# A change to a kernel

A Trainium2 kernel in Tile. Each change is traced through the code before it is run; then its result is given, and at the end why.

## The inputs

From the reference program:

~~~python
D_MODEL = 1024
BATCH = 1
SEQ = 512
DEPTH = 1
ATTN_HEADS = D_MODEL // 256
ATTN_HEAD_DIM = 64
ATTN_V_DIM = 2 * ATTN_HEAD_DIM
ATTN_QK_WIDTH = ATTN_HEADS * 2 * ATTN_HEAD_DIM
ATTN_V_WIDTH = ATTN_HEADS * ATTN_V_DIM
Q_BLOCK = 128
NEG_INF = -1e30
REL_BUCKETS = 32
REL_MAX_DISTANCE = 128
SSM_GROUP_CH = 16
SSM_WIDTH = D_MODEL // 2
SSM_GROUPS = SSM_WIDTH // SSM_GROUP_CH
SSM_STATE = 64
SSM_DT_MIN = 1e-3
SSM_DT_MAX = 1e-1
SSM_EIG_MAX_RE = -1e-4
N_BRANCHES = 2
SPLIT_Q = ATTN_QK_WIDTH
SPLIT_K = SPLIT_Q + ATTN_QK_WIDTH
SPLIT_V = SPLIT_K + ATTN_V_WIDTH
SPLIT_U = SPLIT_V + SSM_WIDTH
IN_WIDTH = SPLIT_U + N_BRANCHES * D_MODEL
MOE_GROUPS = 4
MOE_EXPERTS_PER_GROUP = 8
MOE_EXPERTS = MOE_GROUPS * MOE_EXPERTS_PER_GROUP
MOE_TOP_K = 2
MOE_D_FF = D_MODEL // 2
MOE_BLOCK = 256
NORM_EPS = 1e-6
SUBLN_EPS = 1e-5
kernel_name = 'hybrid_diffattn_s5_hiermoe_block'
~~~

The reference program's inputs, by name, type and shape:

~~~text
x: float32 [1, 512, 1024]
c: float32 [1, 1024]
w_ada: float32 [1, 1024, 6144]
b_ada: float32 [1, 6144]
norm1_g: float32 [1, 1024]
w_in: float32 [1, 1024, 4096]
rel_bias: float32 [32, 4]
lambda_q1: float32 [1, 64]
lambda_k1: float32 [1, 64]
lambda_q2: float32 [1, 64]
lambda_k2: float32 [1, 64]
subln_g: float32 [1, 128]
ssm_lambda_re: float32 [1, 32, 64]
ssm_lambda_im: float32 [1, 32, 64]
ssm_log_step: float32 [1, 32]
ssm_b_re: float32 [1, 32, 64, 16]
ssm_b_im: float32 [1, 32, 64, 16]
ssm_c_re: float32 [1, 32, 16, 64]
ssm_c_im: float32 [1, 32, 16, 64]
ssm_d: float32 [1, 32, 16]
w_glu: float32 [1, 512, 1024]
w_proj_attn: float32 [1, 512, 1024]
w_proj_ssm: float32 [1, 512, 1024]
w_out: float32 [1, 1024, 1024]
norm2_g: float32 [1, 1024]
w_router_group: float32 [1, 1024, 4]
b_router_group: float32 [1, 4]
w_router_expert: float32 [1, 4, 1024, 8]
b_router_expert: float32 [1, 4, 8]
w_expert_in: float32 [1, 32, 1024, 1024]
w_expert_out: float32 [1, 32, 512, 1024]
final_g: float32 [1024]
~~~

## The kernel

This version passes the check below. Parts that the changes do not touch are left out, as marked.

~~~python
import math
from contextlib import ExitStack
import concourse.bass as bass
import concourse.tile as tile
from concourse import mybir
from concourse._compat import with_exitstack
F32 = mybir.dt.float32
F32R = mybir.dt.float32r
BF16 = mybir.dt.bfloat16
I32 = mybir.dt.int32
AF = mybir.ActivationFunctionType
OP = mybir.AluOpType
AX = mybir.AxisListType
PSUM = bass.MemoryType.PSUM
DRAM = bass.MemoryType.DRAM
T, D = 512, 1024
KC = D // 128
NT = T // 128
NE = 32
CAP = 64
H = 4
NST = 16
MAGIC = 12582912.0
TWO_PI = 2.0 * math.pi
# ... lines 25 to 28 left out
LAMBDA_INIT = 0.8 - 0.6 * math.exp(-0.3 * 0)
SUBLN_EPS = 1e-5
LN2_HI = 0.693359375
LN2_LO = math.log(2.0) - LN2_HI
NWS = 4
NWH = 4
RING = 16
COL = {"c": 0, "bada": 8, "g1": 24, "subg": 32, "lre": 33, "lim": 49, "ls": 65, "dsk": 81, "ident": 85, "sel": 213}
NCOL = 217
CST = {"iota": 0, "ustr": 512, "tri": 640, "tri4": 704, "i64": 720, "tok": 784}
NCST = 792
def _ap(t, off, pat):
    a = t[:] if not isinstance(t, bass.AP) else t
    return bass.AP(tensor=a.tensor, offset=a.offset + off, ap=pat)
@with_exitstack
def hybrid_block(ctx: ExitStack, tc: tile.TileContext, x, cols, cst, ada_a, ada_b, b_rows, bc_rows, lamv, relb,
                 onehot, units, rw, rb, bpad, cpad, w_ein, w_eout, out, dbg=None):
    nc = tc.nc
    V, S, G, TE = nc.vector, nc.scalar, nc.gpsimd, nc.tensor
    dbg = dbg or {}
    def dump(name, t):
        if name in dbg:
            nc.sync.dma_start(dbg[name], t)
    per = ctx.enter_context(tc.tile_pool(name="per", bufs=1))
    psum = ctx.enter_context(tc.tile_pool(name="psum", bufs=1, space=PSUM))
    dram = ctx.enter_context(tc.tile_pool(name="dram", bufs=1, space=DRAM))
    def bank(i, shape=(128, 512), name=None):
        return psum.tile(list(shape), F32, tag=f"b{i}", name=name or f"bank{i}")
    p1 = ExitStack()
    late = p1.enter_context(tc.tile_pool(name="late", bufs=1))
    early = p1.enter_context(tc.tile_pool(name="early", bufs=1))
    mid = p1.enter_context(tc.tile_pool(name="mid", bufs=1))
    def t1(tag, shape, dt=F32, name=None):
        pool = late if tag[:-1] == "tmp" else mid if tag[:-1] in ("BT", "CT", "sgA", "xs") else early
        return pool.tile(list(shape), dt, tag=tag, name=name or tag)
    def tt(o, a, b, op, eng=None):
        (eng or V).tensor_tensor(o, a, b, op=op)
    def ts(o, a, s1, op0, s2=None, op1=None, eng=None):
        (eng or V).tensor_scalar(o, a, s1, s2, op0=op0, **({"op1": op1} if op1 is not None else {}))
    def stt(o, a, s, b, op0, op1, **k):
        V.scalar_tensor_tensor(o, a, s, b, op0=op0, op1=op1, **k)
    def f32(a):
        return a.bitcast(F32)
    colt = per.tile([128, NCOL], F32, name="colt")
    nc.sync.dma_start(colt, cols)
    xs = [per.tile([128, D], F32, name=f"X{i}", tag=f"X{i}") for i in range(NT)]
    for i in range(NT):
        nc.sync.dma_start(xs[i], x[i * 128:(i + 1) * 128, :])
    cstt = per.tile([128, NCST], F32, name="cstt")
# ... lines 78 to 80 left out
    def col(name, n=1, off=0):
        return colt[:, COL[name] + off:COL[name] + off + n]
    def const(name, v, dt=F32, shape=(128, 1)):
        t = per.tile(list(shape), dt, name=name)
        V.memset(t, v)
        return t
    eps6 = const("eps6", 1e-6)
    halfpi = const("halfpi", math.pi / 2)
    NU = 52
    wu, wst = {}, {}
    def load(u):
        if u not in wst:
            if u < 48:
                wst[u] = late.tile([128, 1024], F32, tag="WS", bufs=NWS, name=f"ws{u}")
            else:
                wst[u] = per.tile([128, 1024], F32, tag=f"HH{u - 48}", name=f"ws{u}")
            nc.sync.dma_start(wst[u], units[u])
    def unit(u):
        if u in wu:
            return wu[u]
        load(u)
        st = wst[u]
        hi = mid.tile([128, 1024], F32R, tag="WH", bufs=NWH, name=f"wh{u}")
        lo = mid.tile([128, 1024], F32R, tag="WL", bufs=NWH, name=f"wl{u}")
        S.activation(hi, st, AF.Copy)
        tt(lo, st, f32(hi), OP.subtract)
        wu[u] = [(hi[:, 512 * q:512 * q + 512], lo[:, 512 * q:512 * q + 512]) for q in range(2)]
        return wu[u]
    def ahead(u):
        for v in range(u, min(u + 2, NU)):
            unit(v)
    def blk(b, n=1):
        if b % 8 == 0:
            ahead(b // 8)
        hi, lo = unit(b // 8)[(b % 8) // 4]
        o = 128 * (b % 4)
        return hi[:, o:o + 128 * n], lo[:, o:o + 128 * n]
    def mm3(o, w, xx, start, stop, w_first=True):
        wh, wl = w
        xh, xl = xx
        prs = ((wh, xh), (wh, xl), (wl, xh))
        for i, (a, b) in enumerate(prs):
            if not w_first:
                a, b = b, a
            TE.matmul(o, a, b, start=start and i == 0, stop=stop and i == 2)
    def mm3x(o, st, mv, start, stop):
        (sh, sl), (mh, ml) = st, mv
        for i, (a, b) in enumerate(((sh, mh), (sh, ml), (sl, mh))):
            TE.matmul(o, a, b, start=start and i == 0, stop=stop and i == 2)
    cact = early.tile([128, KC], F32, name="cact")
    S.activation(cact, col("c", 8), AF.Silu)
    c32 = early.tile([128, KC, 32], F32, name="c32")
    V.tensor_copy(c32, cact[:, :, None].to_broadcast([128, KC, 32]))
    def sl(t, i):
        return t[:, i]
    def pair(shape=(128, 2, 512), name="pair"):
        return psum.tile(list(shape), F32, tag="b23", name=name)
    def two(i, name):
        if i == 0:
            return [bank(0, name=name), bank(1, name=name)]
        t = pair(name=name)
        return [t[:, 0], t[:, 1]]
    prm = early.tile([128, 32, NST], F32, name="prm")
    names = ("lr", "st", "mag", "ang", "k", "r", "ar", "sn", "cs", "are", "aim", "fh", "fl", "f2h", "f2l", "den", "nr",
             "cor", "coi", "t0", "t1", "mag2", "a2r", "a2i", "er", "ei", "nei")
    P_ = {n: prm[:, i] for i, n in enumerate(names)}
    lre, lim, lst = col("lre", NST), col("lim", NST), col("ls", NST)
    ki = early.tile([128, NST], I32, name="ki")
    def exp_(o, v, k, r):
        ts(r, v, -87.0, OP.max, 88.0, OP.min)
        ts(k, r, 1.0 / math.log(2.0), OP.mult, MAGIC, OP.add)
        ts(k, k, -MAGIC, OP.add)
        stt(r, k, -LN2_HI, r, OP.mult, OP.add)
        stt(r, k, -LN2_LO, r, OP.mult, OP.add)
        ts(o, r, 1.0 / 5040, OP.mult)
        for f in (720, 120, 24, 6, 2, 1):
            stt(o, o, 1.0 / f, r, OP.add, OP.mult)
        ts(ki, k, 127.0, OP.add)
        ts(ki, ki, 23, OP.logical_shift_left)
        stt(o, o, 1.0, ki.bitcast(F32), OP.add, OP.mult)
    def params_a():
        p = P_
        ts(p["lr"], lre, -1e-4, OP.min)
        exp_(p["st"], lst, p["k"], p["t1"])
        tt(p["t0"], p["lr"], p["st"], OP.mult)
        exp_(p["mag"], p["t0"], p["k"], p["t1"])
        tt(p["ang"], lim, p["st"], OP.mult)
    def params_b():
        p = P_
        src = p["ang"]
        for _ in range(2):
# ... lines 172 to 176 left out
            src = p["r"]
        ts(p["r"], p["r"], 3.1415925, OP.min, -3.1415925, OP.max)
        stt(p["ar"], p["r"], -1.0, p["r"], OP.mult, OP.max)
        S.activation(p["sn"], p["r"], AF.Sin)
        S.activation(p["cs"], p["ar"], AF.Sin, bias=halfpi, scale=-1.0)
# ... lines 182 to 210 left out
    def w32(a):
        return a[:, :, None].to_broadcast([128, NST, 32])
    def v32(a):
        return a.rearrange("p (t h) -> p t h", h=32)
    def rsqrt(o, v, tmp):
        ts(o.bitcast(I32), v.bitcast(I32), -0.5, OP.mult, 1597463007.0, OP.add)
        for _ in range(3):
            stt(tmp, o, -0.5, v, OP.mult, OP.mult)
            tt(tmp, tmp, o, OP.mult)
            stt(o, tmp, 1.5, o, OP.add, OP.mult)
    st4 = per.tile([128, 4, NT], F32, name="st4")
# ... lines 222 to 224 left out
        S.activation(scr, xs[i], AF.Square, accum_out=st4[:, 0, i:i + 1])
# ... lines 226 to 232 left out
    tx = [late.tile([128, 512], F32, tag="mag", bufs=2, name="tx") for i in range(2)]
    BT = [t1(f"BT{i}", [128, 2, 4, 128], name=f"BT{i}") for i in range(2)]
    CT = [t1(f"CT{i}", [128, 2, NST, 32], name=f"CT{i}") for i in range(2)]
    G0 = early.tile([128, 4, 32], F32, name="G0")
    def cmul(o_re, o_im, a_re, a_im, b_re, b_im, tmp):
        tt(o_re, a_re, b_re, OP.mult)
        tt(tmp, a_im, b_im, OP.mult)
        tt(o_re, o_re, tmp, OP.subtract)
        tt(o_im, a_re, b_im, OP.mult)
        tt(tmp, a_im, b_re, OP.mult)
        tt(o_im, o_im, tmp, OP.add)
    def load_bc():
        nc.sync.dma_start(bp, bpad)
        nc.sync.dma_start(CT[0].rearrange("p r t h -> p r (t h)"), cpad)
    def setup_b():
        cmul(v32(bb[0]), v32(bb[1]), w32(P_["cor"]), w32(P_["coi"]), v32(bp[:, 0]), v32(bp[:, 1]), v32(tx[0]))
        cmul(v32(abb[0]), v32(abb[1]), w32(P_["are"]), w32(P_["aim"]), v32(bb[0]), v32(bb[1]), v32(tx[0]))
    def setup_t():
        for i, e in enumerate((bb, abb)):
            for ri in range(2):
                ps = bank(6, name="bt")
                for c in range(4):
                    TE.transpose(ps[:, c * 128:(c + 1) * 128], e[ri][:, c * 128:(c + 1) * 128], ident)
                S.copy(BT[i][:, ri].rearrange("p c s -> p (c s)"), ps)
    def setup_c():
# ... lines 258 to 260 left out
        ts(c0[:, 1], c0[:, 1], -1.0, OP.mult)
        ps = bank(6, (128, 4, 32), name="g0")
        for c in range(4):
            for j in range(4):
                for ri in range(2):
                    t_ = 4 * c + j
                    TE.matmul(ps[32 * j:32 * j + 32, c], bb[ri][:, 32 * t_:32 * t_ + 32], c0[:, ri, t_], start=ri == 0,
                              stop=ri == 1, skip_group_check=True)
        S.copy(G0, ps)
    cosT, sinT, magT = [None] * 4, [None] * 4, [None] * 4
    def bT(a, c):
        return a[:, 4 * c:4 * c + 4][:, :, None].to_broadcast([128, 4, 128])
    def table(c):
# ... lines 274 to 285 left out
        S.activation(sinT[c], ph, AF.Sin, scale=6.283185)
        stt(kk, ph, -1.0, ph, OP.mult, OP.max)
        S.activation(cosT[c], kk, AF.Sin, bias=halfpi, scale=-TWO_PI)
        s4 = slice(4 * c, 4 * c + 4)
        cmul(P_["er"][:, s4], P_["ei"][:, s4], P_["a2r"][:, s4], P_["a2i"][:, s4], cosT[c][:, :, 127], sinT[c][:, :, 127],
             P_["t0"][:, s4])
    hh = [per.tile([128, 2, T], F32R, tag=f"HH{k}", name=f"hh{k}") for k in range(4)]
    hl = [per.tile([128, 2, T], F32R, tag=f"HL{k}", name=f"hl{k}") for k in range(4)]
    def hT(k):
        return hh[k // 2][:, k % 2], hl[k // 2][:, k % 2]
    ADA_TAGS = [["sgA0", "sgA1", "xs0", "xs1"], [("k0", "k1"), ("k2", "k3"), ("v0", "v1"), ("v2", "v3")],
                [("q0", "q1"), ("q2", "q3"), ("cos2", "sin2"), ("cos3", "sin3")], ["sgA0", "sgA1", "xs0", "xs1"]]
    au = {}
    def load_ada(cc):
        for i in range(4):
            tg = ADA_TAGS[cc][i]
            src_ = ada_a[4 * cc + i]
            if isinstance(tg, str):
                a = t1(tg, [128, 4, 256], name=f"ada{cc}{i}")
                nc.sync.dma_start(a, src_)
                au[cc, i] = [a[:, k] for k in range(4)]
            else:
                au[cc, i] = []
                for h_ in range(2):
# ... lines 310 to 322 left out
    gsc = early.tile([128, 4, 2, 2], F32, name="gsc")
    def mod_quarter(cc):
        mv = bank(6, (128, 132), name="mv")
        for k in range(KC):
            for j in range(2):
                for piece in range(2):
                    o = 32 * (2 * j + piece)
                    TE.matmul(mv[o:o + 32, :128], c32[:, k], au[cc, 2 * piece + k // 4][k % 4][:, 128 * j:128 * j + 128],
                              start=k == 0, stop=k == KC - 1, skip_group_check=True)
        row = early.tile([128, 128], F32, tag="mrow", name="mrow")
        S.copy(row, mv[:, :128])
        cp = mv[:, 128:132]
        TE.matmul(cp, row, col("sel", 4), start=True, stop=True)
        g, s_ = gsc[:, cc, 0], gsc[:, cc, 1]
        tt(g, cp[:, 0:4:2], col("bada", 2, 2 * cc), OP.add)
# ... lines 338 to 340 left out
    def xpose_x(k):
        xTp[k] = bank(7, name="xT")
        for i in range(NT):
            TE.transpose(xTp[k][:, i * 128:(i + 1) * 128], xs[i][:, k * 128:(k + 1) * 128], ident)
    def make_h(k):
        g = gsc[:, k // 2, 0, k % 2:k % 2 + 1]
        s_ = gsc[:, k // 2, 1, k % 2:k % 2 + 1]
        hf = late.tile([128, T], F32, tag="hf", bufs=2, name="hf")
        S.activation(hT(k)[0], xTp[k], AF.Identity, scale=g, bias=s_)
        S.activation(hf, xTp[k], AF.Identity, scale=g, bias=s_)
        tt(hT(k)[1], hf, f32(hT(k)[0]), OP.subtract)
    acc = two(0, "acc0") + two(1, "acc2") + [bank(m, name=f"acc{m}") for m in (4, 5)]
    def group0(k):
        for m in range(6):
            mm3(acc[m], blk(6 * k + m), hT(k), k == 0, k == KC - 1)
# ... lines 356 to 373 left out
    for c in range(4):
        t = t1(f"u{c}", [128, T])
        S.copy(t, acc[c])
        uT.append(t)
    qT, kT, vt = [None] * 4, [None] * 4, [None] * 4
    def q_evac(h, ps):
        qT[h] = t1(f"q{h}", [128, T])
        S.activation(qT[h], ps, AF.Copy, scale=0.125)
    q_evac(0, acc[4])
    q_evac(1, acc[5])
    dump("u", uT[0])
    dump("q", qT[0])
    flip = [0]
    def abank(name="acc"):
        flip[0] ^= 1
        return bank(flip[0], name=name)
    def in_chunk(b0):
        ps = abank()
        for k in range(KC):
            mm3(ps, blk(b0 + k), hT(k), k == 0, k == KC - 1)
            tick()
        return ps
    def do_qk(m):
        ps = in_chunk(48 + 8 * m)
        if m < 2:
            q_evac(2 + m, ps)
        else:
            kT[m - 2] = t1(f"k{m - 2}", [128, T], name=f"kT{m - 2}")
            S.copy(kT[m - 2], ps)
    def do_v():
        ps = [bank(b, name="vps") for b in (0, 1, 5, 6)]
        for k in range(KC):
            xh, xl = hT(k)
            vw = blk(96 + 4 * k, 4)
            for i in range(NT):
                tk = slice(i * 128, (i + 1) * 128)
                mm3x(ps[i], (xh[:, tk], xl[:, tk]), vw, k == 0, k == KC - 1)
                tick()
        for i in range(NT):
            vt[i] = t1(f"v{i}", [128, T], name=f"vt{i}")
            S.copy(vt[i], ps[i])
    SGS = ["BT0", "BT1", "CT0", "CT1"]
    SGA = ["sgA0", "sgA1", "xs0", "xs1"]
    thA, thS = [None] * 4, [None] * 4
    def do_gate(br, m):
        lst_, tg = ((thA, SGA[m // 2]), (thS, SGS[m // 2]))[br]
        ps = in_chunk(128 + 64 * br + 8 * m)
        if m % 2 == 0:
            lst_[m // 2] = t1(tg, [128, 2, T], name=f"th{br}{m}")
        S.activation(lst_[m // 2][:, m % 2], ps, AF.Tanh, scale=0.5)
    ygh, ygl = [None] * 4, [None] * 4
    def sh4(a, jj):
        return a[:, 2 * jj:2 * jj + 2, None].to_broadcast([128, 2, 2, 128])
    def ssm_rotate(c, zz, jj):
        zr, zi = zz
        bu = pair((128, 2, 2, 256), "bu")
        for j2 in range(2):
            j = 2 * jj + j2
            u2 = uT[c][32 * j:32 * j + 32].rearrange("p (n two) -> p n two", two=2)
            for ri in range(2):
                for par in range(2):
                    TE.matmul(bu[:, j2, ri], BT[1 - par][32 * j:32 * j + 32, ri, c], u2[:, :, par], start=par == 0,
                              stop=par == 1)
        m12 = t1("tmp0", [128, 2, 2, 2, 128], name="m12")
        m34 = t1("tmp1", [128, 2, 2, 2, 128], name="m34")
        cs, sn = sh4(cosT[c], jj), sh4(sinT[c], jj)
        r4, i4 = (bu[:, :, ri].rearrange("p j (a b) -> p j a b", a=2) for ri in range(2))
        tt(m12[:, 0], r4, cs, OP.mult)
        tt(m12[:, 1], i4, sn, OP.mult)
        tt(m34[:, 0], i4, cs, OP.mult)
        tt(m34[:, 1], r4, sn, OP.mult)
        tt(zr[:, :, 2 * jj:2 * jj + 2].rearrange("p a j b -> p j a b"), m12[:, 0], m12[:, 1], OP.add)
        tt(zi[:, :, 2 * jj:2 * jj + 2].rearrange("p a j b -> p j a b"), m34[:, 0], m34[:, 1], OP.subtract)
    def ssm_mag(c):
        mg = late.tile([128, 4, 128], F32, tag="mag", bufs=2, name="mag")
        V.tensor_copy(mg, bT(P_["mag2"], c))
        V.memset(mg[:, :, 0:1], 0.0)
        return mg
    def ssm_scan(c, zz, mg, a):
        zr, zi = zz
        s4 = slice(4 * c, 4 * c + 4)
        er, ei = P_["er"][:, s4], P_["ei"][:, s4]
        mgf = mg.rearrange("p j b -> p (j b)")
        if a:
            it = early.tile([128, 4, 4], F32, tag="inj", bufs=2, name="inj")
            lr_, li_ = zr[:, 0, :, 127], zi[:, 0, :, 127]
            cmul(it[:, 0], it[:, 1], er, ei, lr_, li_, it[:, 2])
            tt(zr[:, 1, :, 0], zr[:, 1, :, 0], it[:, 0], OP.add)
            tt(zi[:, 1, :, 0], zi[:, 1, :, 0], it[:, 1], OP.add)
        for z in zz:
            v = z[:, a].rearrange("p j b -> p (j b)")
            V.tensor_tensor_scan(v, mgf, v, 0.0, op0=OP.mult, op1=OP.add)
    def ssm_back(c, zz, x_, jj):
        m12 = t1("tmp0", [128, 2, 2, 2, 128], name="m12")
        m34 = t1("tmp1", [128, 2, 2, 2, 128], name="m34")
        cs, sn = sh4(cosT[c], jj), sh4(sinT[c], jj)
        r4, i4 = (z[:, :, 2 * jj:2 * jj + 2].rearrange("p a j b -> p j a b") for z in zz)
        tt(m12[:, 0], r4, cs, OP.mult)
        tt(m12[:, 1], i4, sn, OP.mult)
        tt(m34[:, 0], i4, cs, OP.mult)
        tt(m34[:, 1], r4, sn, OP.mult)
        for o, m, op in ((x_[0], m12, OP.subtract), (x_[1], m34, OP.add)):
            tt(o[:, 2 * jj:2 * jj + 2, 1:257].rearrange("p j (a b) -> p j a b", a=2), m[:, 0], m[:, 1], op)
    def ssm_states():
        x_ = [t1(f"xs{i}", [128, 4, 257], name="xri"[0:1] + "ri"[i]) for i in range(2)]
        for t in x_:
            V.memset(t[:, :, 0:1], 0.0)
        return x_
    def ssm_y(c, x_):
        yp = bank(4, (128, 2, 256), "yp")
        for ri in range(2):
            for j in range(4):
                TE.matmul(yp[32 * j:32 * j + 32, 1], CT[0][:, ri, 4 * c + j], x_[ri][:, j, 1:257], start=ri == 0,
                          stop=ri == 1, skip_group_check=True)
        for ri in range(3):
            for j in range(4):
                if ri < 2:
                    TE.matmul(yp[32 * j:32 * j + 32, 0], CT[1][:, ri, 4 * c + j], x_[ri][:, j, 0:256], start=ri == 0,
                              stop=False, skip_group_check=True)
                else:
                    TE.matmul(yp[32 * j:32 * j + 32, 0], G0[32 * j:32 * j + 32, c], uT[c][32 * j:32 * j + 32, 0:512:2],
                              start=False, stop=True, skip_group_check=True)
        f = late.tile([128, T], F32, tag="hf", bufs=2, name="yf")
        u2 = uT[c].rearrange("p (n two) -> p two n", two=2)
        stt(f.rearrange("p (n two) -> p two n", two=2), u2, col("dsk", 1, c), yp, OP.mult, OP.add)
        dump(f"ys5{c}", f)
        S.activation(f, f, AF.Gelu_apprx_tanh)
        ygh[c] = t1(f"u{c}", [128, T], F32R, name=f"ygh{c}")
        ygl[c] = t1(f"cos{c}", [128, T], F32R, name=f"ygl{c}")
        S.copy(ygh[c], f)
        tt(ygl[c], f, f32(ygh[c]), OP.subtract)
    def ztiles(c):
        o = 2 * (c % 2)
        return [per.tile([128, 2, 4, 128], F32, tag=f"X{o + i}", name=f"z{i}") for i in range(2)]
    def ssm_steps():
        zz, xx = {0: ztiles(0)}, {}
        ssm_rotate(0, zz[0], 0)
        yield
        ssm_rotate(0, zz[0], 1)
        yield
        table(1)
        yield
        for c in range(4):
            mg = ssm_mag(c)
            ssm_scan(c, zz[c], mg, 0)
            yield
            ssm_scan(c, zz[c], mg, 1)
            yield
            if c:
                ssm_y(c - 1, xx[c - 1])
                bias_load(c - 1)
                yield
            if c + 2 < 4:
                table(c + 2)
                yield
            if c + 1 < 4:
                zz[c + 1] = ztiles(c + 1)
                ssm_rotate(c + 1, zz[c + 1], 0)
                yield
            xx[c] = ssm_states()
            ssm_back(c, zz[c], xx[c], 0)
            yield
            if c + 1 < 4:
                ssm_rotate(c + 1, zz[c + 1], 1)
                yield
            ssm_back(c, zz[c], xx[c], 1)
            yield
        ssm_y(3, xx[3])
        bias_load(3)
        yield
    mrd = dram.tile([4, D], F32, name="mrd")
    mvb = {}
    AD_TAGS = ["sgA0", "sgA1", "AD0"]
    def ada_unit(i):
        r, k = i // 8, i % 8
        if k == 0:
            mvb[r] = bank(7, (128, 256), name="mvb")
        st = t1(AD_TAGS[i % 3], [128, 1024], name="adaw")
        nc.sync.dma_start(st, ada_b[i])
        for j in range(4):
            TE.matmul(mvb[r][32 * j:32 * j + 32], c32[:, k], st[:, 256 * j:256 * j + 256], start=k == 0, stop=k == KC - 1,
                      skip_group_check=True)
        if k == 7:
            mr = early.tile([128, 256], F32, tag="mr", name="mr")
            nc.sync.dma_start(mr, _ap(b_rows, r * D, [[256, 4], [0, 32], [1, 256]]))
            tt(mr, mvb[r], mr, OP.add)
            nc.sync.dma_start(mrd[r:r + 1].rearrange("o (j n) -> (o j) n", j=4), mr[0:128:32])
    oht = late.tile([33, 640], F32, tag="WS", bufs=NWS, name="oht")
    rbt = early.tile([33, H], F32, name="rbt")
    nc.sync.dma_start(oht, onehot)
    nc.sync.dma_start(rbt, relb)
    lamt = early.tile([128, 4, 64], F32, name="lamt")
    nc.sync.dma_start(lamt, _ap(lamv, 0, [[0, 128], [64, 4], [1, 64]]))
    tv = late.tile([4, 640], F32, tag="WS", bufs=NWS, name="tv")
    for j in range(2):
        ps = bank(5 + j, (4, 320), "tvp")
        TE.matmul(ps, rbt, oht[:, 320 * j:320 * j + 320], start=True, stop=True)
        S.copy(tv[:, 320 * j:320 * j + 320], ps)
    tvd = dram.tile([4, 640], F32, name="tvd")
    nc.sync.dma_start(tvd, tv)
    bsd = dram.tile([H, 128, T], F32, name="bsd")
    nc.sync.dma_start(bsd, _ap(tvd, 127, [[640, H], [-1, 128], [1, T]]))
    Bt = {}
    def bias_load(h):
        Bt[h] = t1(f"sin{h}", [128, T], name=f"B{h}")
        nc.sync.dma_start(Bt[h], bsd[h])
    lmt = per.tile([128, 8], F32, name="lmt")
    for j in range(2):
        V.tensor_tensor_reduce(lamt[:, 2 * j], lamt[:, 2 * j], lamt[:, 2 * j + 1], 1.0, 0.0, OP.mult, OP.add,
                               lmt[:, j:j + 1])
    S.activation(lmt[:, 2:4], lmt[:, 0:2], AF.Exp)
    stt(lmt[:, 4:5], lmt[:, 2:3], LAMBDA_INIT, lmt[:, 3:4], OP.add, OP.subtract)
    nlam = lmt[:, 5:6]
    ts(nlam, lmt[:, 4:5], -1.0, OP.mult)
    g08 = lmt[:, 6:7]
    ts(g08, col("subg"), 1.0 - LAMBDA_INIT, OP.mult)
    NSTEP, NSSM, NADA = 112, 31, 84
    steps = ssm_steps()
    done = [0]
    def tick():
        n = done[0]
        done[0] += 1
        if n >= NSTEP:
            return
        if (n + 1) * NSSM // NSTEP > n * NSSM // NSTEP:
            next(steps, None)
        if n < NADA and (n + 1) * 32 // NADA > n * 32 // NADA:
            ada_unit(n * 32 // NADA)
    for m in range(6):
        do_qk(m)
    do_v()
    for m in range(4):
        do_gate(0, m)
    for _ in steps:
        pass
    yah, yal = [None] * 4, [None] * 4
    def attn(h):
        r0 = early.tile([128, 4 * NT], F32, tag="r0", bufs=2, name="r0")
        pv = bank(4, (128, NT, 128), "pv")
        of = late.tile([128, NT, 128], F32, tag="mag", bufs=2, name="of")
        for qb in range(NT):
            n = 128 * (qb + 1)
            pp = per.tile([128, 2, T], F32, tag=f"X{qb}", name="pp")
            sm = early.tile([128, 8], F32, tag="sm", bufs=4, name="sm")
            ps2 = pair(name="sc") if qb % 2 else None
            for m in range(2):
                ps = ps2[:, m] if qb % 2 else bank(5 + m, name="sc")
                r = slice(64 * m, 64 * m + 64)
                TE.matmul(ps[:, :n], qT[h][r, 128 * qb:128 * qb + 128], kT[h][r, :n], start=True, stop=True)
                V.tensor_tensor_reduce(pp[:, m, :n], ps[:, :n], Bt[h][:, T - n:], 1.0, -3e38, OP.add, OP.max,
                                       sm[:, m:m + 1])
            ts(sm[:, 2:4], sm[:, 0:2], -1.0, OP.mult)
            for m in range(2):
                S.activation(pp[:, m, :n], pp[:, m, :n], AF.Exp, bias=sm[:, 2 + m:3 + m], accum_out=sm[:, 4 + m:5 + m])
            V.reciprocal(sm[:, 6:8], sm[:, 4:6])
            V.tensor_copy(r0[:, qb:qb + 1], sm[:, 6:7])
            stt(sm[:, 7:8], sm[:, 4:5], sm[:, 7:8], nlam, OP.mult, OP.mult)
            stt(pp[:, 0, :n], pp[:, 1, :n], sm[:, 7:8], pp[:, 0, :n], OP.mult, OP.add)
            tp = bank(7, (128, 4, 128), "wtp")
            for kb in range(qb + 1):
                TE.transpose(tp[:, kb], pp[:, 0, 128 * kb:128 * kb + 128], ident)
            wT = t1(f"tmp{qb % 2}", [128, NT, 128], name="wT")
            S.copy(wT[:, :qb + 1], tp[:, :qb + 1])
            for kb in range(qb + 1):
                TE.matmul(pv[:, qb], wT[:, kb], vt[kb][:, 128 * h:128 * h + 128], start=kb == 0, stop=kb == qb)
            S.activation(of[:, qb], pv[:, qb], AF.Square, scale=r0[:, qb:qb + 1], accum_out=r0[:, 4 + qb:5 + qb])
        ts(r0[:, 4:8], r0[:, 4:8], 1.0 / 128, OP.mult, SUBLN_EPS, OP.add)
        rsqrt(r0[:, 8:12], r0[:, 4:8], r0[:, 12:16])
        tt(r0[:, 8:12], r0[:, 8:12], r0[:, 0:4], OP.mult)
        tp = bank(7, (128, NT, 128), "otp")
        for qb in range(NT):
            ts(of[:, qb], pv[:, qb], r0[:, 8 + qb:9 + qb], OP.mult)
            TE.transpose(tp[:, qb], of[:, qb], ident)
        f = late.tile([128, T], F32, tag="hf", bufs=2, name="of")
        yah[h] = t1(f"q{h}", [128, T], F32R, name=f"yah{h}")
        yal[h] = t1(f"k{h}", [128, T], F32R, name=f"yal{h}")
        tpf = tp.rearrange("p a b -> p (a b)")
        S.activation(yah[h], tpf, AF.Copy, scale=g08)
        ts(f, tpf, g08, OP.mult)
        dump(f"o{h}", f)
        tt(yal[h], f, f32(yah[h]), OP.subtract)
    fill = [(0, m) for m in range(4, 8)] + [(1, m) for m in range(8)]
    for h in range(H):
        attn(h)
        for br, m in fill[3 * h:3 * h + 3]:
            do_gate(br, m)
    xs = [per.tile([128, D], F32, name=f"x1_{i}", tag=f"X{i}") for i in range(NT)]
    for i in range(NT):
        nc.sync.dma_start(xs[i], x[i * 128:(i + 1) * 128, :])
    ysh, ysl = [None] * 4, [None] * 4
    for i in range(4):
        pl, pg = two(i % 2, "plg")
        for k in range(4):
            mm3(pl, blk(256 + 8 * i + k), (ygh[k], ygl[k]), k == 0, k == 3)
        for k in range(4):
            mm3(pg, blk(256 + 8 * i + 4 + k), (ygh[k], ygl[k]), k == 0, k == 3)
        th = late.tile([128, T], F32, tag="mag", bufs=2, name="thg")
        S.activation(th, pg, AF.Tanh, scale=0.5)
        f = late.tile([128, T], F32, tag="hf", bufs=2, name="ysf")
        stt(f, th, 1.0, pl, OP.add, OP.mult)
        dump(f"ysf{i}", f)
        ysh[i] = t1(f"v{i}", [128, T], F32R, name=f"ysh{i}")
        ysl[i] = t1(f"sin{i}", [128, T], F32R, name=f"ysl{i}")
        S.copy(ysh[i], f)
        tt(ysl[i], f, f32(ysh[i]), OP.subtract)
    gate1 = t1("tmp0", [128, D], name="gate1")
    g2s = t1("tmp1", [128, D], name="g2s")
    sh2 = [late.tile([128, T], F32, tag="mag", bufs=2, name=f"sh2{i}") for i in range(2)]
    gate2 = per.tile([128, D], F32, name="gate2")
    g2row = late.tile([128, D], F32, tag="WS", bufs=NWS, name="g2row")
    nc.sync.dma_start(g2row, _ap(bc_rows, 0, [[0, 128], [1, D]]))
    nc.sync.dma_start(gate1, _ap(mrd, 0, [[0, 128], [1, D]]))
    for q in range(2):
        nc.sync.dma_start(sh2[q], _ap(mrd, D + T * q, [[0, 128], [1, T]]))
    nc.sync.dma_start(g2s, _ap(mrd, 2 * D, [[0, 128], [1, D]]))
    nc.sync.dma_start(gate2, _ap(mrd, 3 * D, [[0, 128], [1, D]]))
    ts(gate1, gate1, 0.5, OP.mult)
    stt(g2s, g2s, 1.0, g2row, OP.add, OP.mult)
    mh, ml = [None] * 4, [None] * 4
    for i in range(4):
        m2s = []
        for m in (2 * i, 2 * i + 1):
            pA, pS = two(m % 2, "pAS")
            for k in range(4):
                mm3(pA, blk(288 + 8 * m + k), (yah[k], yal[k]), k == 0, k == 3)
            for k in range(4):
                mm3(pS, blk(288 + 8 * m + 4 + k), (ysh[k], ysl[k]), k == 0, k == 3)
            a = t1(f"u{m % 2}", [128, T], name="ma")
            b = t1(f"u{2 + m % 2}", [128, T], name="mb")
            m2 = t1(f"cos{m % 4}", [128, T], name="m2")
            stt(a, thA[i][:, m % 2], 1.0, pA, OP.add, OP.mult)
            stt(b, thS[i][:, m % 2], 1.0, pS, OP.add, OP.mult)
            stt(m2, b, 0.5, a, OP.mult, OP.add)
            dump(f"m2_{m}", m2)
            m2s.append(m2)
        mh[i] = t1(SGA[i], [128, 2, T], F32R, name=f"mh{i}")
        ml[i] = t1(SGS[i], [128, 2, T], F32R, name=f"ml{i}")
        for j in range(2):
            S.copy(mh[i][:, j], m2s[j])
            tt(ml[i][:, j], m2s[j], f32(mh[i][:, j]), OP.subtract)
    rwt = late.tile([128, KC, 36], F32, name="rwt")
    nc.sync.dma_start(rwt, rw)
    crow = late.tile([128, 36], F32, name="crow")
    nc.sync.dma_start(crow, _ap(rb, 0, [[0, 128], [1, 36]]))
    ubf = late.tile([128, 128], BF16, name="ubf")
    V.tensor_copy(ubf, cstt[:, CST["ustr"]:CST["ustr"] + 128])
    obf = per.tile([128, 128], BF16, name="obf")
    V.memset(obf, 1.0)
    Msum = [per.tile([128, NE], BF16, name=f"Ms{i}") for i in range(NT)]
    Rm = per.tile([128, NT, NE], F32, name="Rm")
    Rk = per.tile([128, NT, NE], F32, name="Rk")
    Cw = per.tile([128, NT, NE], F32, name="Cw")
    cwt = per.tile([128, NT, NE // 2, 6], F32R, name="cwt")
    nx = per.tile([128, NT, 8], F32, name="nx")
    La = late.tile([128, NT, 36], F32, name="La")
    rk32 = late.tile([128, NT, 4, 8], F32, name="rk32")
    rk4 = late.tile([128, NT, 4], F32, name="rk4")
    oga = late.tile([128, NT, 4], F32, name="oga")
    Ma = late.tile([128, NT, 4, 8], BF16, name="Ma")
    tri8 = cstt[:, CST["tri"]:CST["tri"] + 64].rearrange("p (i j) -> p i j", j=8)
    tri4 = cstt[:, CST["tri4"]:CST["tri4"] + 16].rearrange("p (i j) -> p i j", j=4)
    h2h, h2l, h2f, xg_ = ([None] * NT for _ in range(4))
    def n_(i, j):
        return nx[:, i, j:j + 1]
    def inv_norm(i, s_):
        v, y, t = n_(i, 4), n_(i, 5), n_(i, 6)
        S.activation(t, s_, AF.Sqrt, bias=eps6, scale=1.0 / D)
        ts(v, s_, 1.0 / D, OP.mult, 1e-6, OP.add)
        V.reciprocal(y, t)
        stt(t, y, -0.5, v, OP.mult, OP.mult)
        tt(t, t, y, OP.mult)
        stt(n_(i, 7), t, 1.5, y, OP.add, OP.mult)
        return n_(i, 7)
    def rank_of(rk, v, n, g, tri):
        sh_ = [128, g, n, n]
        gt = late.tile([128, g, n, n], BF16, tag=f"gt{n}", bufs=1, name="gt")
        eq = late.tile([128, g, n, n], BF16, tag=f"eq{n}", bufs=1, name="eq")
        vj, vi = v[:, :, None, :].to_broadcast(sh_), v[:, :, :, None].to_broadcast(sh_)
        tt(gt, vj, vi, OP.is_gt)
        tt(eq, vj, vi, OP.is_equal)
        tt(eq, eq, tri[:, None].to_broadcast(sh_), OP.mult)
        tt(gt, gt, eq, OP.add)
        V.tensor_reduce(rk, gt, axis=AX.X, op=OP.add)
    def x1_part(i, hf_, ps):
        cs = slice(512 * hf_, 512 * hf_ + 512)
        t = late.tile([128, T], F32, tag="hf", bufs=2, name="pg")
        tt(t, ps, gate1[:, cs], OP.mult)
        tt(xs[i][:, cs], xs[i][:, cs], t, OP.add)
        if hf_ == 0:
            xg_[i] = per.tile([128, D], F32, tag=f"HL{i}", name="xg")
        tt(xg_[i][:, cs], xs[i][:, cs], g2s[:, cs], OP.mult, eng=V if hf_ else G)
        S.activation(t, xs[i][:, cs], AF.Square, accum_out=n_(i, hf_))
    def mtile(k, i):
        tk = slice(128 * i, 128 * i + 128)
        return mh[k // 2][:, k % 2, tk], ml[k // 2][:, k % 2, tk]
    def logits(src_):
        tp = pair((128, KC, 128), "h2tp")
        for k in range(KC):
            TE.transpose(tp[:, k], src_[k // 4][:, 128 * (k % 4):128 * (k % 4) + 128], ident)
        hT_ = late.tile([128, KC, 128], F32, tag="WS", bufs=NWS, name="h2T")
        for q in range(2):
            S.copy(hT_[:, 4 * q:4 * q + 4], tp[:, 4 * q:4 * q + 4])
        lp = bank(7, (128, 36), "lp")
        for k in range(KC):
            TE.matmul(lp, hT_[:, k], rwt[:, k], start=k == 0, stop=k == KC - 1)
        return lp
    def stage_a(i):
        ps = bank(i % 2, name="po2")
        for k in range(KC):
            mm3x(ps, mtile(k, i), unit(48 + k // 2)[k % 2], k == 0, k == KC - 1)
        x1_part(i, 1, ps)
        dump(f"x1_{i}", xs[i])
        tt(n_(i, 2), n_(i, 0), n_(i, 1), OP.add)
        inv_norm(i, n_(i, 2))
    lps = {}
    def stage_b(i):
        lps[i] = logits((xg_[i][:, :512], xg_[i][:, 512:]))
        r_ = n_(i, 7)
        h2f[i] = late.tile([128, D], F32, tag="WS", bufs=NWS, name="h2f")
        for q in range(2):
            cs = slice(512 * q, 512 * q + 512)
            stt(h2f[i][:, cs], xg_[i][:, cs], r_, sh2[q], OP.mult, OP.add)
    P0 = late.tile([128, NT, 2, CAP], F32R, name="P0")
    xg0 = [bank(4 + q, name="xg") for q in range(2)]
    def stage_c(i):
        L = La[:, i]
        stt(L, lps[i], n_(i, 7), crow, OP.mult, OP.add)
        dump(f"lg{i}", L)
        rank_of(rk32[:, i], L[:, 4:36].rearrange("p (g e) -> p g e", e=8), 8, 4, tri8)
        rank_of(rk4[:, i:i + 1], L[:, None, 0:4], 4, 1, tri4)
        ts(oga[:, i], rk4[:, i], 0.0, OP.is_equal)
        ogb = oga[:, i][:, :, None].to_broadcast([128, 4, 8])
        stt(Ma[:, i], rk32[:, i], 2.0, ogb, OP.is_lt, OP.mult)
        M = Ma[:, i].rearrange("p g e -> p (g e)")
        rp = bank(6, (128, NE), "rp")
        TE.matmul(rp, ubf, M, start=True, stop=i == 0)
        if i:
            TE.matmul(rp, obf, Msum[i - 1], start=False, stop=True)
        stt(Rm[:, i], M, -1000.0, rp, OP.mult, OP.add)
        tt(P0[:, i], i64[:, None, :].to_broadcast([128, 2, CAP]), Rm[:, i, 0:2, None].to_broadcast([128, 2, CAP]),
           OP.is_equal)
        if i:
            tt(Msum[i], Msum[i - 1], M, OP.add)
        else:
            V.tensor_copy(Msum[i], M)
        S.copy(Rk[:, i], rp)
        h2h[i] = per.tile([128, D], F32R, tag=f"HH{i}", name=f"h2h{i}")
        S.copy(h2h[i], h2f[i])
        h2l[i] = per.tile([128, D], F32R, tag=f"HL{i}", name=f"h2l{i}")
        tt(h2l[i], h2f[i], f32(h2h[i]), OP.subtract, eng=V if i == 3 else G)
        xg_mm(xg0, P0, i)
    def xg_mm(xg, P, i):
        l = P[:, i].rearrange("p a b -> p (a b)")
        for q in range(2):
            for w, hx in enumerate((h2h, h2l)):
                TE.matmul(xg[q], l, hx[i][:, 512 * q:512 * q + 512], start=i == 0 and w == 0, stop=i == NT - 1 and w == 1)
    def weights():
        zz = late.tile([128, 8, NT], F32, name="zz")
        lg, le = La[:, :, 0:4], La[:, :, 4:36]
        e4 = late.tile([128, NT, 4], F32, name="e4")
        o1 = late.tile([128, NT, 32], F32, tag="o1", name="o1")
        o2 = late.tile([128, NT, 32], F32, tag="o2", name="o2")
        pr = late.tile([128, 4, 4, 32], F32, tag="hf", bufs=2, name="pr")
        def z3(j, n):
            return zz[:, j][:, :, None].to_broadcast([128, NT, n])
        V.tensor_reduce(zz[:, 0], lg, axis=AX.X, op=OP.max)
        tt(e4, lg, z3(0, 4), OP.subtract)
        S.activation(e4, e4, AF.Exp)
        ogb = oga[:, :, :, None].to_broadcast([128, NT, 4, 8])
        stt(o1.rearrange("p t (g e) -> p t g e", e=8), rk32, 0.0, ogb, OP.is_equal, OP.mult)
        tt(o2, Ma.rearrange("p t g e -> p t (g e)"), o1, OP.subtract)
        tt(pr[:, 0], le, o1, OP.mult)
        tt(pr[:, 1], le, o2, OP.mult)
        V.tensor_reduce(zz[:, 1], e4, axis=AX.X, op=OP.add)
        V.tensor_reduce(zz[:, 2], pr[:, 0], axis=AX.X, op=OP.add)
        V.tensor_reduce(zz[:, 3], pr[:, 1], axis=AX.X, op=OP.add)
        tt(zz[:, 4], zz[:, 3], zz[:, 2], OP.subtract)
        S.activation(zz[:, 4], zz[:, 4], AF.Exp)
        stt(zz[:, 5], zz[:, 4], 1.0, zz[:, 1], OP.add, OP.mult)
        V.reciprocal(zz[:, 6], zz[:, 5])
        tt(zz[:, 7], zz[:, 6], zz[:, 4], OP.mult)
        tt(o1, o1, z3(6, 32), OP.mult)
        tt(o2, o2, z3(7, 32), OP.mult)
        tt(Cw, o1, o2, OP.add)
        c4 = Cw.rearrange("p t (q e) -> p t q e", e=2)
        hi = cwt[:, :, :, 0:4:2]
        V.tensor_copy(hi, c4)
        tt(cwt[:, :, :, 1:4:2], c4, f32(hi), OP.subtract)
        V.tensor_copy(cwt[:, :, :, 4:6], cstt[:, CST["tok"]:CST["tok"] + 2 * NT].rearrange("p (t b) -> p t b", b=2)[
            :, :, None, :].to_broadcast([128, NT, NE // 2, 2]))
    po = two(0, "po") + two(1, "po")
    for k in range(KC):
        if k % 2 == 0:
# ... lines 867 to 887 left out
    weights()
    cnt = bank(6, (128, NE), "cnt")
    TE.matmul(cnt, obf, Msum[NT - 1], start=True, stop=True)
    cf = per.tile([128, 2], F32, name="cf")
    V.tensor_reduce(cf[:, 0:1], cnt, axis=AX.X, op=OP.max)
    ci = per.tile([128, 1], I32, name="ci")
    V.tensor_copy(ci, cf[:, 0:1])
# ... lines 895 to 897 left out
    p2 = ctx.enter_context(tc.tile_pool(name="p2", bufs=1, reuse_waits="tile"))
    p2r = ctx.enter_context(tc.tile_pool(name="p2r", bufs=1, reuse_waits="tile"))
    NP = NE // 2
    ring = {}
    nring = [0]
    def slot(name):
        nring[0] += 1
        return p2r.tile([128, 2, D], F32, tag=f"r{nring[0] % RING}", name=name)
    def fetch(p):
        if p >= NP or p in ring:
            return
        r = []
        for q in range(6):
            for e in range(2):
                t = slot(f"w{p}_{q}_{e}")
                src_ = w_ein[2 * p + e, 256 * q:256 * q + 256] if q < 4 else w_eout[2 * p + e, 256 * (q - 4):256 * (q - 3)]
                nc.sync.dma_start(t, src_.rearrange("(k p) f -> p k f", p=128))
                r.append(t)
        ring[p] = r
    disp = {}
    def xpose(dst, src_, n, b):
        for q in range(0, n, 4):
            tp = bank(b + (q // 4) % 2, (128, 4, 128), "xtp")
            for k in range(4):
                TE.transpose(tp[:, k], src_[:, 128 * (q + k):128 * (q + k) + 128], ident)
            (S.copy if q else V.tensor_copy)(dst[:, q:q + 4], tp)
    def dispatch(p):
        if p:
            P = p2.tile([128, NT, 2, CAP], F32R, tag="P", name="P")
            tt(P, i64[:, None, None, :].to_broadcast([128, NT, 2, CAP]),
               Rm[:, :, 2 * p:2 * p + 2, None].to_broadcast([128, NT, 2, CAP]), OP.is_equal)
            xg = [bank(4 + q, name="xg") for q in range(2)]
            for i in range(NT):
                xg_mm(xg, P, i)
        else:
            P, xg = P0, xg0
        ix = bank(6, (128, 6), "ix")
        for i in range(NT):
            TE.matmul(ix, P[:, i].rearrange("p a b -> p (a b)"), cwt[:, i, p], start=i == 0, stop=i == NT - 1)
        xsb = p2.tile([128, D], F32, tag="xsb", name="xsb")
        for q in range(2):
            (S.copy if q else V.tensor_copy)(xsb[:, 512 * q:512 * q + 512], xg[q])
        ws = p2.tile([128, 8], F32, tag="ws", bufs=3, name="ws")
        V.tensor_copy(ws[:, 0:6], ix)
# ... lines 942 to 945 left out
        PT = p2.tile([128, T], F32R, tag="PT", bufs=2, name="PT")
        ts(PT, iota, ws[:, 7:8], OP.is_equal)
        xT = p2.tile([128, KC, 128], F32, tag="xT", bufs=2, name="xT")
        xpose(xT, xsb, KC, 6)
        disp[p] = (xT, ws, PT)
    def act(hid):
        a = p2.tile([128, 512], F32, tag="sa", name="sa")
        S.activation(a, hid[0], AF.Silu)
        tt(a, a, hid[1], OP.mult)
        hT_ = p2.tile([128, 4, 128], F32, tag="hT", name="hT")
        xpose(hT_, a, 4, 7)
        return hT_
    def combine(p, yb, then=None):
        xT, ws, PT = disp[p]
        ys = []
        for q in range(2):
            cs = slice(512 * q, 512 * q + 512)
            yf = p2.tile([128, 512], F32, tag="yf", bufs=2, name="yf")
            stt(yf, yb[q], ws[:, 6:7], gate2[:, cs], OP.mult, OP.mult)
            yh = p2.tile([128, 512], F32R, tag="yh", bufs=2, name="yh")
            yl = p2.tile([128, 512], F32R, tag="yl", bufs=2, name="yl")
            S.copy(yh, yf)
            tt(yl, yf, f32(yh), OP.subtract)
            ys.append((yh, yl))
        for i, q in [(i, q) for i in range(NT) for q in range(2)] if then else [(i, q) for q in range(2) for i in range(NT)]:
            cs = slice(512 * q, 512 * q + 512)
            ps = bank(4 + (i + (q if then else 0)) % 2, name="cb")
            for w in range(2):
                TE.matmul(ps, PT[:, 128 * i:128 * i + 128], ys[q][w], start=w == 0, stop=w == 1)
# ... lines 975 to 977 left out
    def overflow():
        cov = p2.tile([128, NT, NE], F32, tag="cov", name="cov")
        ts(cov, Rk, float(CAP), OP.is_ge)
        tt(cov, cov, Cw, OP.mult)
        covd = dram.tile([NE, 128, NT], F32, name="covd")
        for i in range(NT):
            nc.sync.dma_start(covd[:, :, i].rearrange("e p -> p e"), cov[:, i])
        with tc.For_i(0, NE) as e:
            cv = p2.tile([128, NT], F32, tag="cv", name="cv")
            nc.sync.dma_start(cv, covd[bass.ds(e, 1)].rearrange("e p t -> p (e t)"))
            for i in range(NT):
                xsb = p2.tile([128, D], F32, tag="xsb", name="oxs")
                tt(xsb, f32(h2h[i]), f32(h2l[i]), OP.add)
                xT = p2.tile([128, KC, 128], F32, tag="xT", bufs=2, name="oxT")
                xpose(xT, xsb, KC, 6)
                hid = [bank(q, name="ohid") for q in range(2)]
                for kq in range(4):
                    w = slot("ow")
# ... lines 996 to 1000 left out
                hT_ = act(hid)
                yb = [bank(4 + q, name="oyb") for q in range(2)]
                for fq in range(2):
                    w = slot("ow")
# ... lines 1005 to 1009 left out
                for q in range(2):
                    cs = slice(512 * q, 512 * q + 512)
                    yf = p2.tile([128, 512], F32, tag="yf", bufs=2, name="oyf")
                    stt(yf, yb[q], cv[:, i:i + 1], gate2[:, cs], OP.mult, OP.mult)
                    tt(xs[i][:, cs], xs[i][:, cs], yf, OP.add)
    p2r.tile([128, 2, D], F32, tag="r0", name="low")
# ... lines 1016 to 1020 left out
    for p in range(NP):
        fetch(p)
        fetch(p + 1)
        xT = disp[p][0]
        hid = [bank(q, name="hid") for q in range(2)]
        for k in range(KC):
            for q in range(2):
                for e in range(2):
                    TE.matmul(hid[q][64 * e:64 * e + 64], xT[:, k, 64 * e:64 * e + 64],
                              ring[p][2 * (k // 2) + e][:, k % 2, 512 * q:512 * q + 512], start=k == 0, stop=k == KC - 1,
                              skip_group_check=True)
        if pend is not None:
            combine(*pend)
# ... lines 1034 to 1036 left out
        if p == NP - 1:
            ov = nc.values_load(ci[0:1, 0:1], min_val=0, max_val=2 * T)
            with tc.If(ov > CAP):
                overflow()
        yb = two(1, "yb")
        for f in range(4):
            for q in range(2):
                for e in range(2):
                    TE.matmul(yb[q][64 * e:64 * e + 64], hT_[:, f, 64 * e:64 * e + 64],
                              ring[p][8 + 2 * (f // 2) + e][:, f % 2, 512 * q:512 * q + 512], start=f == 0, stop=f == 3,
                              skip_group_check=True)
        pend = (p, yb)
    fg = slot("fg")[:, 0]
    nc.sync.dma_start(fg, _ap(bc_rows, D, [[0, 128], [1, D]]))
    def finish(i):
        fo = slot("fo")
        S.activation(fo[:, 1], xs[i], AF.Square, accum_out=n_(i, 2))
        r_ = inv_norm(i, n_(i, 2))
        stt(fo[:, 0], xs[i], r_, fg, OP.mult, OP.mult)
        nc.sync.dma_start(out[128 * i:128 * i + 128, :], fo[:, 0])
    combine(*pend, then=finish)
_INS = []
def _layout(inputs):
# ... lines 1060 to 1062 left out
    L = {}
# ... lines 1064 to 1066 left out
    def colv(v):
        return v.reshape(-1, 128).T
    def states(v):
        return v.reshape(NST, 2, 64).transpose(1, 2, 0).reshape(128, NST)
# ... lines 1071 to 1081 left out
    L["cst"] = np.concatenate([
        np.tile(iot, (128, 1)), np.triu(np.ones((128, 128), f), 1),
        np.tile(np.tril(np.ones((8, 8), f), -1).reshape(1, 64), (128, 1)),
        np.tile(np.tril(np.ones((4, 4), f), -1).reshape(1, 16), (128, 1)), np.tile(iot[:64] - 1000, (128, 1)), tok], 1)
# ... lines 1086 to 1104 left out
    def kblocks(m):
        return [m[:, :, 128 * j:128 * j + 128].transpose(0, 1, 2) for j in range(m.shape[2] // 128)]
# ... lines 1107 to 1111 left out
    def bym(mat):
        for m in range(mat.shape[2] // 128):
            for kc in range(mat.shape[0]):
                blocks.append(mat[kc, :, 128 * m:128 * m + 128])
# ... lines 1116 to 1154 left out
def kernel(**inputs):
    import numpy as np
    import concourse.bacc as bacc
    from concourse.bass_utils import run_bass_kernel_spmd
    arrays = _layout(inputs)
    nc = bacc.Bacc("TRN2", target_bir_lowering=False, num_devices=1, dynamic_dma_scratch_size=1024)
    args = [nc.dram_tensor(k, a.shape, mybir.dt.from_np(a.dtype), kind="ExternalInput").ap() for k, a in arrays.items()]
    o = nc.dram_tensor("out", (T, D), F32, kind="ExternalOutput").ap()
    with tile.TileContext(nc, schedule_with_timeline_sim=True) as tc:
        hybrid_block(tc, *args, o)
    r = run_bass_kernel_spmd(nc, [arrays], core_ids=[0])
    return r.results[0]["out"].reshape(1, T, D)
~~~

## The check

Each version is built for the chip and then run in the instruction-level simulator with its race detector on. The run must end, and the outputs must be finite and agree with the reference within bounds. A version can fail by a data race, a semaphore race, a deadlock, NaN or inf, wrong values, a read of memory that it has not written, or a refusal by the build. The simulator fills memory that was never written with NaN and refuses most reads of bytes that still belong to an earlier tile. Tile gives a tile its slot at its first write; tiles of one tag take their slots in the order in which the code first writes them, while other ready work may be reordered; a deadlock over slots is found when the kernel is built. The race detector takes semaphore waits and drains, with what follows from them, as order. Queue order serves between TensorE's matmuls and transposes, except in the row-tile case below; on another engine it does not order a compute instruction's write after an earlier compute instruction's read, whatever the distance. It also counts as data races, when nothing orders them, two engines on one PSUM bank and 32-partition quadrant, reads included; two matmuls from different row tiles of one tiling mode into one bank and quadrant; and two Pool instructions in which different Q7 cores both read or both write the same 16 partitions, the cores being counted from each operand's start partition. A wait on an engine's compute instruction covers its earlier compute instructions. Most reads of SBUF or PSUM bytes last written under another tensor's name are refused, padding included.

## Change 1, to the kernel above

~~~diff
--- before.py
+++ after.py
@@ -615,12 +615,12 @@
             n = 128 * (qb + 1)
             pp = per.tile([128, 2, T], F32, tag=f"X{qb}", name="pp")
             sm = early.tile([128, 8], F32, tag="sm", bufs=4, name="sm")
-            ps2 = pair(name="sc") if qb % 2 else None
+            ps2 = [bank(5 + m, name="sc") for m in range(2)] if qb < 2 else two(1, "sc")
             for m in range(2):
-                ps = ps2[:, m] if qb % 2 else bank(5 + m, name="sc")
                 r = slice(64 * m, 64 * m + 64)
-                TE.matmul(ps[:, :n], qT[h][r, 128 * qb:128 * qb + 128], kT[h][r, :n], start=True, stop=True)
-                V.tensor_tensor_reduce(pp[:, m, :n], ps[:, :n], Bt[h][:, T - n:], 1.0, -3e38, OP.add, OP.max,
+                TE.matmul(ps2[m][:, :n], qT[h][r, 128 * qb:128 * qb + 128], kT[h][r, :n], start=True, stop=True)
+            for m in range(2):
+                V.tensor_tensor_reduce(pp[:, m, :n], ps2[m][:, :n], Bt[h][:, T - n:], 1.0, -3e38, OP.add, OP.max,
                                        sm[:, m:m + 1])
             ts(sm[:, 2:4], sm[:, 0:2], -1.0, OP.mult)
             for m in range(2):
@@ -655,8 +655,8 @@
     fill = [(0, m) for m in range(4, 8)] + [(1, m) for m in range(8)]
     for h in range(H):
         attn(h)
-        for br, m in fill[3 * h:3 * h + 3]:
-            do_gate(br, m)
+    for br, m in fill:
+        do_gate(br, m)
     xs = [per.tile([128, D], F32, name=f"x1_{i}", tag=f"X{i}") for i in range(NT)]
     for i in range(NT):
         nc.sync.dma_start(xs[i], x[i * 128:(i + 1) * 128, :])
~~~

### Trace

1. The diff, hunk by hunk.
- Hunk 1, in `attn`: the score tiles `ps2` become banks `b5`/`b6` for qb 0, 1 and the `b23` pair for qb 2, 3 (before: by parity). Both score matmuls now precede both `tensor_tensor_reduce`. Touches tags b5, b6, b23, `pp`, `sm`, `qT`, `kT`, `Bt`.
- Hunk 2: the twelve `do_gate` calls of `fill` move behind all four `attn(h)`. Touches b0/b1 (`abank`), WS/WH/WL, sgA/xs/BT/CT tags, HH/HL, `tick`.

2. Shapes. `two(1, "sc")` returns `[t[:, 0], t[:, 1]]` of `pair()`, shape (128, 2, 512) fp32, 4096 bytes a partition, one 2 KiB bank per half.
- qb 0: n=128, b5 and b6, columns 0:128.
- qb 1: n=256, b5 and b6.
- qb 2: n=384, pair halves.
- qb 3: n=512, pair halves, 2048 bytes, exactly one bank.
No new tag, no larger tile. Each reduce has one PSUM input, `ps2[m][:, :n]`, written over the same columns by the matmul of the same m with `start=True, stop=True`. Written range and read range match.

3. The two score matmuls are now adjacent on TensorE. `r = slice(64 * m, 64 * m + 64)` starts the operands at partitions 0 and 64: different row tiles, both writing partitions 0:128. The Trainium skill, page "PSUM — Partial Sum Buffer", states that different row tiles must not access one bank at the same time. Do they share a bank? For qb<2 they are two live tiles, tags b5 and b6. For qb≥2 they are one tile, at byte offsets 0 and 2048, with PSUM tiles padded to banks: m=0 fills bytes 0..2047 at most, m=1 bytes 2048..4095. Different banks in all four trips.

4. Reduce m=0 against matmul m=1, two engines possibly at once: the banks differ by step 3. Each reduce reads what its matmul wrote, a read-after-write that Tile orders by semaphore. `start=True` on one half clears written-bits of that bank only.

5. Consecutive reuse of a tag, new in this version. `psum` has bufs=1. The b5 tile of qb 1 needs the release of the qb 0 tile, whose accessors are one matmul and one reduce. The reduce needs `pp` (tag X0), `sm` and `Bt[h]`; none depends on qb 1. Likewise b6, and b23 from qb 2 to qb 3, released after both reduces of qb 2. The new matmul (row tile 0 into half 0) waits on that release, so on VectorE reads that follow both earlier matmuls. Across heads: b5 of (h+1, qb 0) follows (h, qb 1); b23 of (h+1, qb 2) follows (h, qb 3). The chains are linear.

6. First-write order. For qb<2 both tiles are created before either write; they carry different tags, each written once per trip in code order. Earlier holders: b5/b6 from `vps` in `do_v`, freed by `S.copy(vt[i], ps[i])`; b23 from `bu`, freed in `ssm_rotate`. All precede `attn(0)`.

7. Hunk 2, data. `do_gate` reads `blk(128 + 64 * br + 8 * m + k)` and `hT(k)`, writes `thA`/`thS`. `attn` reads neither those nor `blk`. The first readers, `thA[i][:, m % 2]` and `thS[i][:, m % 2]`, sit in the `mh, ml` loop, after `for br, m in fill`. The order within `fill` is kept: units 20..23 for (0, 4..7), 24..31 for (1, 0..7), then unit 32 at `blk(256)`. `flip` is toggled only by `abank`, in the same sequence. `lst_[m // 2]` is created at even m and completed at odd m as before.

8. Does `tick()` move any work? Calls before `attn`: 6×8 in `do_qk` = 48, 8×4 in `do_v` = 32, 4×8 in `do_gate(0, 0..3)` = 32; total 112 = `NSTEP`. Every moved call meets `if n >= NSTEP: return`. No SSM or ada work shifts.

9. Slot cycle between gates and attention? Gate tags: b0, b1, WS, WH, WL, xs0/xs1 (m 4..7), BT0..CT1. Attention tags: r0, b4..b7, b23, mag, X0..X3, sm, tmp0/1, hf, q, k. Disjoint. xs, BT and CT are freed by `ssm_y`/`ssm_rotate`, drained at `for _ in steps`. `ahead(19)` has already built unit 20, which now holds one of four WH/WL slots through attention; attention requests none. HH/HL stay live until the last gate; units 48..51 on HH come later in code. Every slot request waits only on earlier code.

10. Per-engine neighbours. In code order, ScalarE now has Exp, Square and Copy without Tanh between heads; values are unaffected. No semaphore is hand-written in either hunk, so no hand-written wait is removed. Pool sizes are unchanged.

11. Weighing. No step reached a fault; arithmetic is unchanged. The riskiest new access is the back-to-back pair of row-tile matmuls into one `b23` tile at qb 2 and 3, closed by `return [t[:, 0], t[:, 1]]` on the (128, 2, 512) shape, which places them in separate banks. The residual risk is a slot deadlock at build, for which steps 5 and 9 found no cycle. The version should pass.

Verdict before the run: it passes the check (chance of passing: 88 in 100).

### Result

The version passed the check.

## Why change 1 passed

A near version failed with a data race:

~~~text
PsumBankConflict: PSUM bank conflict (core 0): PE WRITE(sc_1957) and the earlier PE WRITE(sc_1957) both use PSUM bank 5, partitions 0-31, and nothing orders them: the earlier instruction is PE instruction #947 and engine PE is only synchronized with PE instructions through #878. PSUM collision: two Tensor Engine matmuls from different row tiles (stationary operands at SBUF partitions 0 and 64, tiling mode 64x128) write the same PSUM bank quadrant (partitions 0-127 and 0-127) without ordering. The PE array runs different row tiles of one tiling mode concurrently; on trn2 this is NRT error 1004 (PSUM_COLLISION) at 4 or more fp32 columns per matmul and silently wrong sums at 1-2 columns.
[cut]
~~~

From that version to this one:

~~~diff
--- before.py
+++ after.py
@@ -616,10 +616,10 @@
             pp = per.tile([128, 2, T], F32, tag=f"X{qb}", name="pp")
             sm = early.tile([128, 8], F32, tag="sm", bufs=4, name="sm")
-            ps2 = bank(5, (128, 2, 256), "sc") if qb < 2 else pair(name="sc")
+            ps2 = [bank(5 + m, name="sc") for m in range(2)] if qb < 2 else two(1, "sc")
             for m in range(2):
                 r = slice(64 * m, 64 * m + 64)
-                TE.matmul(ps2[:, m, :n], qT[h][r, 128 * qb:128 * qb + 128], kT[h][r, :n], start=True, stop=True)
+                TE.matmul(ps2[m][:, :n], qT[h][r, 128 * qb:128 * qb + 128], kT[h][r, :n], start=True, stop=True)
             for m in range(2):
-                V.tensor_tensor_reduce(pp[:, m, :n], ps2[:, m, :n], Bt[h][:, T - n:], 1.0, -3e38, OP.add, OP.max,
+                V.tensor_tensor_reduce(pp[:, m, :n], ps2[m][:, :n], Bt[h][:, T - n:], 1.0, -3e38, OP.add, OP.max,
                                        sm[:, m:m + 1])
             ts(sm[:, 2:4], sm[:, 0:2], -1.0, OP.mult)
@@ -641,5 +641,5 @@
         rsqrt(r0[:, 8:12], r0[:, 4:8], r0[:, 12:16])
         tt(r0[:, 8:12], r0[:, 8:12], r0[:, 0:4], OP.mult)
-        tp = bank(6, (128, NT, 128), "otp")
+        tp = bank(7, (128, NT, 128), "otp")
         for qb in range(NT):
             ts(of[:, qb], pv[:, qb], r0[:, 8 + qb:9 + qb], OP.mult)
~~~

The point at risk is the pair of score matmuls in `attn`. `r = slice(64 * m, 64 * m + 64)` starts their operands at partitions 0 and 64, so they are different row tiles, and both write partitions 0-127. The rule comes from the Trainium skill, page "PSUM — Partial Sum Buffer", and the message agrees with it: different row tiles of one tiling mode may not write one bank and quadrant at once, and TensorE queue order does not separate them.

The line that keeps this right is `ps2 = [bank(5 + m, name="sc") for m in range(2)] if qb < 2 else two(1, "sc")`. For qb 0 and 1 each m has its own tile, `b5` or `b6`. For qb 2 and 3 the (128, 2, 512) fp32 pair gives each m 2048 bytes, one whole bank.

The near version had `bank(5, (128, 2, 256), "sc")`: 2 × 256 × 4 = 2048 bytes, a single bank, with m=0 at byte 0 and m=1 at byte 1024. Its message names both writes as `sc_1957` in bank 5, with stationary operands at partitions 0 and 64; the trip is likely qb 0. Disjoint columns gave no protection.

Moving `fill` shifts no `tick` work: 48 + 32 + 32 = 112 = `NSTEP` calls precede `attn`. A chip run: not run.

The trace in hindsight. Step 3 decided it: row tiles 0 and 64 land in separate banks on all four trips. Its word "now" in "now adjacent on TensorE" is false: the earlier kernel had only a VectorE reduce between the two matmuls, and already wrote both into one `pair` tile at qb 1 and 3. Step 11's "riskiest new access" is therefore new only at qb 2; the near version broke at qb < 2, which step 3 also closed. The counts hold: 112 ticks, units 20..23, 24..31, 32. Step 1 wrongly lists the sgA tags among those the moved gates touch: `SGA[m // 2]` for m 4..7 gives `xs0` and `xs1` only, as step 9 has it. Step 6's list of earlier bank holders rests partly on the left-out lines of `table`, unflagged. The pass settles step 11's doubt about a slot deadlock at build.

To carry over. When a change reassigns the PSUM destinations of matmuls of one tiling mode whose operands start at different partitions (0 and 64 here) and whose outputs share quadrants, work out the byte range of each output on every trip and confirm that each row tile has its own 2 KiB bank, or that a wait or an explicit drain separates them. Disjoint columns of one bank are not enough.
